# A change to a kernel

A Trainium2 kernel in Tile. Each change is traced through the code before it is run; then its result is given, and at the end why.

## The reference

~~~python
import numpy as np
def setup_inputs():
    n = 10_000_000
    num_segments = 10000
    return {
        "data": np.random.randn(n).astype(np.float32),
        "segment_ids": np.sort(np.random.randint(0, num_segments, n)),
    }
def reference(data: np.ndarray, segment_ids: np.ndarray) -> np.ndarray:
    num_segments = int(segment_ids.max()) + 1
    sums = np.zeros(num_segments, dtype=np.float32)
    counts = np.zeros(num_segments, dtype=np.float32)
    np.add.at(sums, segment_ids, data)
    np.add.at(counts, segment_ids, 1)
    return sums / np.maximum(counts, 1)
import numpy as _np_drawn
_drawn = setup_inputs
def setup_inputs():
    _np_drawn.random.seed(111897659)
    return _drawn()
~~~

## The kernel

This version passes the check below. Parts that the changes do not touch are left out, as marked.

~~~python
from collections import defaultdict
from contextlib import ExitStack
import concourse.bass as bass
import concourse.tile as tile
from concourse import bass_utils, mybir
from concourse.masks import make_identity
from concourse._compat import with_exitstack
FP32 = mybir.dt.float32
BF16 = mybir.dt.bfloat16
I32 = mybir.dt.int32
I64 = mybir.dt.int64
ALU = mybir.AluOpType
ACT = mybir.ActivationFunctionType
AX = mybir.AxisListType
P = 128
D = 78125
L = 875
S = 175
K = L // S
NR = 90
LAST = D - (NR - 1) * L
TAIL = LAST - S
W = S
WO = 232
HO = WO // 2
E = 20
NX = NR + E
FAR = float(1 << 18)
EVENS = list(range(0, 45, 2))
ODDS = list(range(1, 45, 2))
NE, NOD = len(EVENS), len(ODDS)
LEAD = 5
ORDER = EVENS[:LEAD]
for _i in range(NOD):
    ORDER.append(ODDS[_i])
    ORDER += EVENS[LEAD + _i : LEAD + _i + 1]
# ... lines 37 to 103 stand in the diff
ND = 2 * SHIFT + 1
NT1 = 91
M1 = 7
R1 = 8 * M1 - 2
R2 = NR + 4
RM = 74
LATE = list(range(RM, NR, 4))[5 - LEAD :]
RE = 84
C1, CA, C2 = 31, 67, 48
class Later(Exception):
    pass
def general_path(tc, pool, ppool, data, segment_ids, out2d, ramp):
    nc = tc.nc
    CH, U = 125, 5
    HI, LO = 79, 128
    data_p = data.rearrange("(p d) -> p d", p=P)
    ids_p = segment_ids.rearrange("(p d) -> p d", p=P)
    acc = pool.tile([HI, 2 * LO], FP32, name="g_acc")
    nc.vector.memset(acc, 0.0)
    with tc.For_i(0, D, CH) as c:
        i64 = pool.tile([P, CH], I64, name="g_i64")
        dat = pool.tile([P, CH], FP32, name="g_dat")
        part = pool.tile([P, CH], I32, name="g_part")
        hi = pool.tile([P, CH], FP32, name="g_hi")
        lo = pool.tile([P, CH], FP32, name="g_lo")
        nc.sync.dma_start(out=i64, in_=ids_p[:, bass.ds(c, CH)])
        nc.sync.dma_start(out=dat, in_=data_p[:, bass.ds(c, CH)])
        low = i64.bitcast(I32)[:, 0 : 2 * CH : 2]
        nc.vector.tensor_scalar(
            out=part, in0=low, scalar1=7, scalar2=None, op0=ALU.arith_shift_right
        )
        nc.vector.tensor_copy(out=hi, in_=part)
        nc.vector.tensor_scalar(
            out=part, in0=low, scalar1=LO - 1, scalar2=None, op0=ALU.bitwise_and
        )
        nc.vector.tensor_copy(out=lo, in_=part)
        with tc.For_i(0, CH, U) as j:
            prod = ppool.tile([HI, 2 * LO], FP32, name="g_prod")
            for u in range(U):
                oh = pool.tile([P, HI], FP32, name="g_oh")
                ol = pool.tile([P, 2 * LO], FP32, name="g_ol")
                at = bass.ds(j + u, 1)
                nc.vector.tensor_scalar(
                    out=oh, in0=ramp[:, 0:HI], scalar1=hi[:, at], scalar2=None, op0=ALU.is_equal
                )
                nc.vector.tensor_scalar(
                    out=ol[:, 0:LO], in0=ramp[:, 0:LO], scalar1=lo[:, at], scalar2=None, op0=ALU.is_equal
                )
                nc.vector.tensor_scalar(
                    out=ol[:, LO : 2 * LO], in0=ol[:, 0:LO], scalar1=dat[:, at], scalar2=None, op0=ALU.mult
                )
                nc.tensor.matmul(out=prod, lhsT=oh, rhs=ol, start=u == 0, stop=u == U - 1)
            nc.vector.tensor_add(out=acc, in0=acc, in1=prod)
    cnt = pool.tile([HI, LO], FP32, name="g_cnt")
    nc.vector.tensor_scalar(out=cnt, in0=acc[:, 0:LO], scalar1=1.0, scalar2=None, op0=ALU.max)
    nc.vector.reciprocal(out=cnt, in_=cnt)
    nc.vector.tensor_mul(out=cnt, in0=cnt, in1=acc[:, LO : 2 * LO])
# ... lines 161 to 164 left out
def own_outputs(t, o):
    def at(off, ap):
        return bass.AP(o.tensor, o.offset + off, ap)
    return [
# ... lines 169 to 171 left out
        (t[7:120:8, 78:NO], at(SHIFT + 624, [[625, 15], [1, 1]])),
# ... lines 173 to 180 left out
):
# ... lines 182 to 189 left out
    cpool = ctx.enter_context(tc.tile_pool(name="cpool", bufs=1))
    dpool = ctx.enter_context(tc.tile_pool(name="dpool", bufs=16))
    gpool = ctx.enter_context(tc.tile_pool(name="gpool", bufs=1))
    fpool = ctx.enter_context(tc.tile_pool(name="fpool", bufs=1))
    ppool = ctx.enter_context(tc.tile_pool(name="ppool", bufs=1, space=bass.MemoryType.PSUM))
# ... lines 195 to 222 left out
    def view(ap, dims):
        return bass.AP(ap.tensor, ap.offset, [list(ap.ap[0])] + dims)
    nc.scalar.activation(
        out=gt32[:, :, 0 : 2 * WO : 2], in_=view(q5[:, 0, 0:1], [[0, RING], [0, WO]]), func=ACT.Copy
# ... lines 227 to 229 left out
    nc.gpsimd.iota(wb_i[:, 0 : NR - 1], pattern=[[L, NR - 1]], base=-S, channel_multiplier=D)
    nc.gpsimd.iota(wb_i[:, NR - 1 : NR], pattern=[[0, 1]], base=(NR - 1) * L - TAIL, channel_multiplier=D)
# ... lines 232 to 234 left out
    nc.gpsimd.iota(i_i, pattern=[[1, L]], base=S, channel_multiplier=0)
# ... lines 236 to 238 left out
    nc.gpsimd.iota(rp_i[:, 0:NR], pattern=[[L, NR]], base=-S, channel_multiplier=0)
    nc.gpsimd.iota(rp_i[:, NR:NX], pattern=[[L, E]], base=D - S, channel_multiplier=0)
# ... lines 241 to 243 left out
    nc.gpsimd.iota(ur_i, pattern=[[7, NX]], base=0, channel_multiplier=0)
# ... lines 245 to 247 left out
    nc.gpsimd.iota(pc_i, pattern=[[0, 1]], base=0, channel_multiplier=1)
# ... lines 249 to 254 left out
    nc.vector.tensor_scalar(
        out=plast, in0=pc, scalar1=float(P - 1), scalar2=1.0e6, op0=ALU.is_equal, op1=ALU.mult
# ... lines 257 to 259 left out
    nc.gpsimd.iota(sp_i, pattern=[[0, 1]], base=8 * SHIFT, channel_multiplier=625)
# ... lines 261 to 271 left out
    nc.gpsimd.iota(jj_i, pattern=[[1, P]], base=0, channel_multiplier=0)
# ... lines 273 to 284 left out
    FFP = cpool.tile([P, NX + 1], FP32, name="FFP")
    FF = FFP[:, 1:]
# ... lines 287 to 301 left out
    def own(t, i, j):
        return view(t[:, 4 * i : 4 * i + 1], [[4, j - i], [1, 2]])
    def odd(t, i, j):
        return view(t[:, 4 * i + 2 : 4 * i + 3], [[4, j - i], [1, 2]])
    def each(t, r, n):
        return view(t[:, r : r + 1], [[4, n]])
    def pair(t):
        return view(t[:, 0:1], [[2, NOD], [1, 2]])
    slots, queue, made = {}, [], set()
    def mark(what, rows):
        made.update((what, r) for r in rows)
    def need(what, rows):
        if not all((what, r) in made for r in rows):
            raise Later(what, [r for r in rows if (what, r) not in made])
# ... lines 316 to 334 left out
    def limits(a, b):
# ... lines 336 to 338 left out
        def s2():
            nc.vector.tensor_scalar(
                out=NB[:, a:b], in0=BT[:, a:b], scalar1=1.0, scalar2=None, op0=ALU.not_equal
            )
            mark('NB', range(a, b))
        return [s1, s2]
    def first_look(i, j):
        last = j == NE
# ... lines 347 to 352 left out
        def s1():
            v.tensor_reduce(
                out=e(SG), in_=view(pr32[:, 4 * i, 0:1], [[8 * K, j - i], [2 * K, 2], [2, K]]), axis=AX.X, op=ALU.add
            )
        def s2():
            v.scalar_tensor_tensor(
                out=e(ST), in0=view(pr32[:, 4 * i + 1, 0:1], [[8 * K, j - i], [2 * K, 2]]), scalar=float(K),
                in1=e(SG), op0=ALU.mult, op1=ALU.subtract,
            )
        def s3():
            need('NB', rows_of(i, j, 0))
            v.scalar_tensor_tensor(
                out=e(ST), in0=e(NB), scalar=FAR, in1=e(ST), op0=ALU.mult, op1=ALU.add
            )
        def s4():
            room(2 * (j - i))
            v.scalar_tensor_tensor(
                out=e(IDX), in0=e(ST), scalar=float(S), in1=e(wb), op0=ALU.mult, op1=ALU.add
            )
            if last:
                c = slice(NR - 1, NR)
                v.scalar_tensor_tensor(
                    out=IDX[:, c], in0=ST[:, c], scalar=float(TAIL), in1=wb[:, c], op0=ALU.mult, op1=ALU.add
                )
            for r in rows_of(i, j, 0):
                gather(r, W)
        def s5():
            v.scalar_tensor_tensor(
                out=e(YY), in0=e(ST), scalar=float(K + 1), in1=e(SG), op0=ALU.mult, op1=ALU.add
            )
            if last:
                v.tensor_scalar(
                    out=tl, in0=ST[:, NR - 1 : NR], scalar1=-1.0, scalar2=float(TAIL - S),
                    op0=ALU.add, op1=ALU.mult,
                )
        return [s0, s1, l2, s2, s3, s4, s5]
    def add_ids(r):
# ... lines 390 to 392 left out
        w = W if r % 4 < 2 else WO
        nc.scalar.activation(
            out=junk_a[:, 0:w], in_=gt32[:, slots[r], 0 : 2 * w : 2], func=ACT.Copy,
            accum_out=GS[:, r : r + 1],
        )
    def second_look(i, j):
        def s1():
            e = lambda t: own(t, i, j)
            need('GS', rows_of(i, j, 0))
            mark('KK', rows_of(i, j, 0))
            nc.vector.scalar_tensor_tensor(
                out=e(KK), in0=e(YY), scalar=float(S // K), in1=e(GS), op0=ALU.mult, op1=ALU.subtract
            )
            if j == NE:
                nc.vector.tensor_add(out=KK[:, NR - 1 : NR], in0=KK[:, NR - 1 : NR], in1=tl)
        return [s1]
    def prepare(i, j):
        def s1():
# ... lines 411 to 415 left out
            e.tensor_scalar(
                out=own(LN, i, j), in0=own(NB, i, j), scalar1=-1024.0 * FAR, scalar2=-3.0 * L,
                op0=ALU.mult, op1=ALU.add,
            )
            e.tensor_scalar(
                out=o(FB), in0=o(NB), scalar1=128.0 * FAR, scalar2=float(L - HO), op0=ALU.mult, op1=ALU.add
# ... lines 422 to 424 left out
            e.tensor_scalar(
                out=o(WV), in0=view(pr32[:, 4 * i + 2, 0:1], [[8 * K, n], [2 * K, 2]]),
                scalar1=float(WO), scalar2=float(WO), op0=ALU.mult, op1=ALU.add,
# ... lines 428 to 430 left out
    def bridge(i, j):
# ... lines 432 to 442 left out
        def s2():
            v.scalar_tensor_tensor(
                out=LL[:, i:j], in0=each(LK, 4 * i + 1, n), scalar=float(L), in1=each(LK, 4 * i, n),
                op0=ALU.add, op1=ALU.max,
            )
# ... lines 448 to 451 left out
        def s4():
            v.scalar_tensor_tensor(
                out=DD[:, i:j], in0=SM[:, i:j], scalar=-4.0, in1=DD[:, i:j], op0=ALU.add, op1=ALU.mult
            )
        def s5():
            v.scalar_tensor_tensor(
                out=each(CC, 4 * i + 2, n), in0=DD[:, i:j], scalar=-1.0 / 6.0, in1=LL[:, i:j],
                op0=ALU.mult, op1=ALU.add,
            )
            v.scalar_tensor_tensor(
                out=each(CC, 4 * i + 3, n), in0=DD[:, i:j], scalar=1.0 / 6.0, in1=RR[:, i:j],
                op0=ALU.mult, op1=ALU.add,
# ... lines 464 to 475 left out
        return [s1, s2, s3, s4, s5, s6, s7, s8]
    def bridged(i, j):
        def s1():
            need('GS', rows_of(i, j, 2))
            mark('KK', rows_of(i, j, 2))
            nc.vector.tensor_sub(out=odd(KK, i, j), in0=odd(ZV, i, j), in1=odd(GS, i, j))
        return [s1]
    def hits():
        def s1():
# ... lines 485 to 487 left out
            e.tensor_scalar(
                out=pair(uu), in0=view(pr32[:, 2, 0:1], [[8 * K, NOD], [2 * K, 2]]), scalar1=float(WO),
                scalar2=float(HO), op0=ALU.mult, op1=ALU.add,
            )
            e.tensor_tensor(out=pair(uu), in0=pair(uu), in1=o(GS), op=ALU.subtract)
            e.tensor_tensor(out=uu, in0=uu, in1=uu, op=ALU.mult)
            e.tensor_scalar(out=uu, in0=uu, scalar1=(HO - 0.5) ** 2, scalar2=None, op0=ALU.is_gt)
            mark('bad', [0])
            e.tensor_tensor(out=pair(bad[:, 2 * NX + 8 :]), in0=pair(uu), in1=o(BT), op=ALU.mult)
        return [s1]
    def total(t):
        n = min(2 * L, D - 2 * t * L)
        mark('T', [2 * t, 2 * t + 1])
        nc.scalar.activation(
            out=junk_a[:, 0:n], in_=tiles[t][:, 0:n], func=ACT.Copy, accum_out=T[:, 2 * t : 2 * t + 1]
        )
    def split(r):
        need('KK', [r])
        mark('A', [r])
        n = min(L, D - r * L)
        d = tiles[r // 2][:, (r % 2) * L : (r % 2) * L + n]
        nc.vector.scalar_tensor_tensor(
            out=junk_v[:, 0:n], in0=iota[:, 0:n], scalar=KK[:, r : r + 1], in1=d,
            op0=ALU.is_ge if r % 2 else ALU.is_lt, op1=ALU.mult,
            accum_out=(B if r % 2 else A)[:, r : r + 1],
        )
    def middles(a, b, w=2):
        n = len(range(a, b, w))
        def odd(t):
            return view(t[:, a + 1 : a + 2], [[w, n]])
        def even(t):
            return view(t[:, a : a + 1], [[w, n]])
        def s1():
            need('A', [*range(a, b, w), *range(a + 1, b, w)])
            need('T', range(a, b, w))
            nc.vector.tensor_sub(out=odd(A), in0=even(T), in1=even(A))
        def s2():
            nc.vector.tensor_sub(out=odd(A), in0=odd(A), in1=odd(B))
            mark('M', [*range(a, b, w), *range(a + 1, b, w)])
        return [s1, s2]
    base1 = cpool.tile([P, 1], FP32, name="base1")
    delta = cpool.tile([P, 1], FP32, name="delta")
    dm = cpool.tile([P, ND], FP32, name="dm")
    KEY = cpool.tile([P, NX + PAD], FP32, name="KEY")
    RB = cpool.tile([P, R2], FP32, name="RB")
    RX = cpool.tile([P, E], FP32, name="RX")
    PS = cpool.tile([P, R2 + 1], FP32, name="PS")
    PX = cpool.tile([P, E + 1], FP32, name="PX")
    MX = cpool.tile([P, E], FP32, name="MX")
    XX = cpool.tile([P, NX], FP32, name="XX")
    RF = cpool.tile([P, NX + PAD], FP32, name="RF")
    sel = cpool.tile([P, NT1 // 7, 7, 8], FP32, name="sel")
    tab = cpool.tile([P, NT1], FP32, name="tab")
    tax = cpool.tile([P, NT1], FP32, name="tax")
    DG = cpool.tile([P, ND, P], FP32, name="DG")
    acc = ppool.tile([P, NO], FP32, name="acc")
    KL = cpool.tile([P, R2 - R1], FP32, name="KL")
    pa = cpool.tile([P, CA - C1, RM - R1], FP32, name="pa")
    xa = cpool.tile([P, CA - C1, RM - R1], FP32, name="xa")
    pb = cpool.tile([P, NO - C2, R2 - RM], FP32, name="pb")
# ... lines 548 to 554 stand in the diff
    OUT = cpool.tile([P, NO], FP32, name="OUT")
    nc.vector.memset(RF, 0.0)
    bad = cpool.tile([P, 2 * NX + 8 + 2 * NOD], FP32, name="bad")
    for t in (tab, tax, add, nbw, bad):
        shape = [[0, n] for _, n in list(t.ap)[1:]]
        nc.scalar.activation(out=t, in_=view(q5[:, 0, 0:1], shape), func=ACT.Copy)
    nc.vector.memset(PS[:, 0:1], 0.0)
    nc.vector.memset(PX[:, 0:1], 0.0)
    nc.gpsimd.memset(KEY, -1000.0)
    j1 = cpool.tile([P, NX], FP32, name="j1")
    j2 = cpool.tile([P, NX], FP32, name="j2")
    jb = cpool.tile([P, 4], FP32, name="jb")
    vx = cpool.tile([P, 1], FP32, name="vx")
    bads = cpool.tile([P, 1], FP32, name="bads")
    badi = cpool.tile([P, 1], I32, name="badi")
    ext = ppool.tile([P, 5 * E + 1], FP32, name="ext")
    badp = ppool.tile([P, 1], FP32, name="badp")
    def windows(ap, m0, m1):
        return view(ap[:, 8 * m0 : 8 * m0 + 1], [[8, m1 - m0], [1, 7], [1, 8]])
    def positions(a, b):
        need('NB', range(a, b))
        mark('Q', range(a, b))
        nc.vector.scalar_tensor_tensor(
            out=QQ[:, a:b], in0=NB[:, a:b], scalar=-512.0 * FAR, in1=rp[:, a:b], op0=ALU.mult, op1=ALU.add
        )
    def extend():
        def s1():
            for f in middles(0, E):
                f()
            nc.vector.tensor_copy(out=V[:, 0 : E + 1], in_=VI[:, 0 : E + 1])
        def s2():
            need('KK', range(E))
            need('NB', range(E))
            need('M', range(E))
            mark('KK', range(NR, NX))
            sh = ident[:, 1 : P + 1]
            nc.tensor.matmul(
                out=ext[:, 0 : 5 * E], lhsT=sh, rhs=q5[:, :, PAD : PAD + E], start=True, stop=True
            )
            nc.tensor.matmul(
                out=ext[:, 5 * E : 5 * E + 1], lhsT=sh, rhs=V[:, E : E + 1], start=True, stop=True
            )
        def s3():
            mark('V', [0])
            nc.vector.tensor_copy(
                out=q5[:, :, PAD + NR : PAD + NX],
# ... lines 601 to 610 left out
        return [s1, s2, s3, s4, s5]
    def keys(a, b):
# ... lines 613 to 617 left out
        def s2():
            need('V', [] if b <= NR else [0])
            need('VI', range(a, b) if b <= NR else [])
            need('base1', [0])
            v = VI[:, a:b] if b <= NR else V[:, a:b]
            nc.vector.tensor_scalar(
                out=KEY[:, PAD + a : PAD + b], in0=v, scalar1=base1[:, 0:1], scalar2=None, op0=ALU.subtract
            )
            mark('KEY', range(a, b))
            if a == 0:
                nc.vector.tensor_sub(out=delta, in0=sp, in1=base1)
# ... lines 629 to 637 left out
        return [s1, s2, s3, s4]
    def checked(c):
        e = nc.vector
        e.scalar_tensor_tensor(
            out=bad[:, c], in0=j2[:, c], scalar=21.75 * 21.75, in1=BT[:, c], op0=ALU.is_gt, op1=ALU.mult
        )
    def tracks(c):
        nc.vector.scalar_tensor_tensor(
            out=j1[:, c], in0=KEY[:, PAD + c.start : PAD + c.stop], scalar=-8.0, in1=ur[:, c],
            op0=ALU.mult, op1=ALU.add,
        )
    def check():
        v = nc.vector
        c = 2 * NX
        def s1():
            need('KEY', [*range(RC), *range(NR, NX)])
            need('NB', [*range(RC), *range(NR, NX)])
# ... lines 655 to 659 left out
        def s2():
            v.tensor_mul(out=j2, in0=j1, in1=j1)
            v.tensor_sub(out=jb[:, 1:2], in0=V[:, R2 : R2 + 1], in1=V[:, NR : NR + 1])
        def s3():
            checked(slice(0, RC))
# ... lines 665 to 667 left out
        def s4():
            checked(slice(NR, NX))
            v.scalar_tensor_tensor(
                out=bad[:, c : c + 1], in0=pc, scalar=0.0, in1=jb[:, 0:1], op0=ALU.is_equal, op1=ALU.mult
# ... lines 672 to 687 left out
        return [s1, s2, s3, s4, s5, s6]
    def recheck():
        v = nc.vector
        c = 2 * NX
        x = slice(RC, RE)
        def s1():
            need('KEY', range(RC, RE))
# ... lines 695 to 697 left out
        def s2():
            v.tensor_mul(out=j2[:, x], in0=j1[:, x], in1=j1[:, x])
        def s3():
            v.scalar_tensor_tensor(
                out=bad[:, NX:c], in0=BT[:, 0:NX], scalar=-1.0, in1=BT[:, 0:NX], op0=ALU.add, op1=ALU.mult
            )
        def s5():
            mark('bad', [4])
            checked(x)
        return [s1, s2, s3, s5]
    def bounds():
        v = nc.vector
        c = 2 * NX
        def s1():
            need('VI', [RM])
            v.scalar_tensor_tensor(
                out=bad[:, c + 6 : c + 7], in0=sp, scalar=float(C2), in1=VI[:, RM : RM + 1],
                op0=ALU.add, op1=ALU.is_gt,
            )
        def s2():
            need('VI', [RM - 1])
            v.scalar_tensor_tensor(
                out=bad[:, c + 7 : c + 8], in0=sp, scalar=float(CA), in1=VI[:, RM - 1 : RM],
                op0=ALU.add, op1=ALU.is_le,
            )
            mark('bad', [5])
        return [s1, s2]
    def sentinel():
        m = NR * K + 1 - NPR
        nc.scalar.activation(
            out=pr_flat.bitcast(I32)[:, 2 * NPR : 2 * (NPR + m)].rearrange("p (a b) -> p a b", b=2),
            in_=view(snt32[:, 0:1], [[0, m], [1, 2]]), func=ACT.Copy,
        )
    def first_outputs():
        need('tab', [0])
        nc.sync.dma_start(out=out2d[0:SHIFT, :].rearrange("n u -> u n"), in_=tab[0:1, 0:SHIFT])
    def values():
        need('bad', [2])
        verdict_reg.append(nc.values_load(badi[0:1, 0:1], min_val=0, max_val=1))
    def verdict():
        def s1():
            need('bad', [0, 1, 4, 5])
            nc.scalar.activation(out=junk_a[:, 0 : 2 * NX + 8 + 2 * NOD], in_=bad, func=ACT.Copy, accum_out=bads)
            mark('bad', [3])
            nc.tensor.matmul(out=badp, lhsT=ones, rhs=bads, start=True, stop=True)
        def s2():
            need('bad', [3])
            mark('bad', [2])
            nc.vector.tensor_scalar(out=badi, in0=badp, scalar1=0.0, scalar2=None, op0=ALU.not_equal)
        return [s1, s2]
    def counts(a, b):
        n = b - a
        ps = fpool.tile([P, n], FP32, name="ps")
        ct = fpool.tile([P, n], FP32, name="ct")
        def s1():
            need('KK', range(a, b))
            need('Q', range(a, b))
            nc.vector.tensor_add(out=ps, in0=KK[:, a:b], in1=QQ[:, a:b])
        def s2():
            nc.vector.tensor_tensor_scan(
                out=PS[:, a + 1 : b + 1], data0=ps, data1=ps, initial=PS[:, a : a + 1],
                op0=ALU.max, op1=ALU.max,
            )
            need('PS', range(0, a))
            mark('PS', range(a, b))
        def s3():
            nc.vector.tensor_sub(out=ct, in0=ps, in1=PS[:, a:b])
        def s4():
            nc.vector.reciprocal(out=ct, in_=ct)
        def s5():
            c = min(b, NR)
            need('RF', [NR] if c < b else [])
            mark('RB', range(a, b))
            nc.vector.tensor_mul(out=RB[:, a:c], in0=BT[:, a:c], in1=ct[:, 0 : c - a])
            if c < b:
                nc.vector.tensor_mul(out=RB[:, c:b], in0=MX[:, 0 : b - c], in1=ct[:, c - a : n])
        return [s1, s2, s3, s4, s5]
    def sums(a, b, weigh=True):
        m1, m2 = middles(a, min(b, NR))
        def s2():
            need('M', range(max(a - 1, 0), min(b, NR)))
            nc.vector.tensor_add(out=XX[:, a:b], in0=A[:, a:b], in1=q5[:, 4, PAD + a - 1 : PAD + b - 1])
        def s3():
            nc.vector.tensor_tensor_scan(
                out=FF[:, a:b], data0=NBP[:, a:b], data1=XX[:, a:b], initial=FFP[:, a : a + 1],
                op0=ALU.mult, op1=ALU.add,
            )
            need('FF', range(0, a))
            mark('FF', range(a, b))
        def s4():
            need('RB', range(a, b))
            mark('RF', range(a, b))
            nc.vector.tensor_mul(out=RF[:, PAD + a : PAD + b], in0=FF[:, a:b], in1=RB[:, a:b])
        return [m1, m2, s2, s3, s4] if weigh else [m1, m2, s2, s3]
    def ext_rows():
        ps = fpool.tile([P, E], FP32, name="psx")
        bp = fpool.tile([P, E], FP32, name="bpx")
        ct = fpool.tile([P, E], FP32, name="ctx")
        x = slice(NR, NX)
        v = nc.vector
        def s1():
            need('V', [0])
            need('NB', range(NR, NX))
            v.tensor_add(out=ps, in0=rp[:, x], in1=KK[:, x])
            v.tensor_add(out=XX[:, x], in0=A[:, x], in1=q5[:, 4, PAD + NR - 1 : PAD + NX - 1])
        def s2():
            v.tensor_mul(out=bp, in0=ps, in1=BT[:, x])
            v.tensor_tensor_scan(
                out=FF[:, x], data0=NBP[:, x], data1=XX[:, x], initial=FFP[:, 0:1], op0=ALU.mult, op1=ALU.add
            )
        def s3():
            v.tensor_tensor_scan(
                out=PX[:, 1 : E + 1], data0=bp, data1=bp, initial=PX[:, 0:1], op0=ALU.max, op1=ALU.max
            )
        def s4():
            v.tensor_sub(out=ct, in0=ps, in1=PX[:, 0:E])
        def s5():
            v.tensor_scalar(out=ct, in0=ct, scalar1=1.0, scalar2=None, op0=ALU.max)
            v.scalar_tensor_tensor(
                out=MX, in0=PX[:, 0:E], scalar=0.0, in1=BT[:, x], op0=ALU.is_gt, op1=ALU.mult
            )
        def s6():
            v.reciprocal(out=ct, in_=ct)
        def s7():
            v.tensor_mul(out=RX, in0=ct, in1=MX)
        def s8():
            mark('RF', range(NR, NX))
            v.tensor_mul(out=RF[:, PAD + NR : PAD + NX], in0=FF[:, x], in1=RX)
            v.scalar_tensor_tensor(
                out=MX, in0=PX[:, 0:E], scalar=0.0, in1=BT[:, x], op0=ALU.is_equal, op1=ALU.mult
            )
        return [s1, s2, s3, s4, s5, s6, s7, s8]
    def select(m0, m1):
        def s1():
            if m1 * 8 > R1 + 2:
                need('KEY', range(NR, NX))
            else:
                need('KEY', range(max(8 * m0 - PAD, 0), 8 * m1 + 8 - 2 - PAD - 2))
            mark('SEL', range(m0, m1))
            nc.vector.tensor_tensor(
                out=sel[:, m0:m1], in0=windows(KEY, m0, m1),
                in1=view(jj[:, 7 * m0 : 7 * m0 + 1], [[7, m1 - m0], [1, 7], [0, 8]]), op=ALU.is_equal,
            )
        return [s1]
    def table(m0, m1, t):
        def s1():
# ... lines 844 to 848 left out
            nc.vector.tensor_tensor(
                out=sel[:, m0:m1], in0=sel[:, m0:m1], in1=windows(RF, m0, m1), op=ALU.mult
            )
        def s2():
            mark('tab' if t is tab else 'tax', range(m0, m1))
            nc.vector.tensor_reduce(
                out=t[:, 7 * m0 : 7 * m1].rearrange("p (m k) -> p m k", k=7), in_=sel[:, m0:m1],
                axis=AX.X, op=ALU.add,
            )
        return [s1, s2]
    T1, CE = 7 * M1, 7 * M1 - ND + 1
    def diags():
        def one(d):
            def f():
                need('dm', [0])
                mark('DG', [d])
                nc.scalar.activation(out=DG[:, d, :], in_=ident[:, 0:P], func=ACT.Copy, scale=dm[:, d : d + 1])
            return f
        return [one(d) for d in range(ND)]
    def place(c0, c1, t):
        def one(d):
            def f():
# ... lines 871 to 873 left out
                need('acc', [] if first else [0])
                mark('acc', [0])
                a, b = (0, NO) if first else (c0, c1)
                nc.tensor.matmul(
                    out=acc[:, a:b], lhsT=DG[:, d, :], rhs=t[:, a + d : b + d], start=first, stop=False
                )
                mark('place', [(t is tab, d)])
            return f
        return [one(d) for d in range(ND)]
    def pick(e, o, c0, n, a, b):
        w = b - a
        def s1():
            c = min(b, NR)
            need('VI', range(a, c))
            need('V', [0] if c < b else [])
            e.tensor_scalar(
                out=KL[:, a - R1 : c - R1], in0=VI[:, a:c], scalar1=sp[:, 0:1], scalar2=None, op0=ALU.subtract
            )
            if c < b:
                e.tensor_scalar(
                    out=KL[:, c - R1 : b - R1], in0=V[:, c:b], scalar1=sp[:, 0:1], scalar2=None,
                    op0=ALU.subtract,
                )
        def s2():
            mark('pick', range(a, b))
            k, j = view(KL[:, a - R1 : a - R1 + 1], [[0, n], [1, w]]), view(jj[:, c0 : c0 + 1], [[1, n], [0, w]])
            if e is nc.vector:
                e.tensor_tensor(out=o, in0=k, in1=j, op=ALU.is_equal)
            else:
                e.tensor_tensor(out=o, in0=k, in1=j, op=ALU.subtract)
                e.tensor_scalar(out=o, in0=o, scalar1=0.0, scalar2=None, op0=ALU.is_equal)
        return [s1, s2]
    def spread(a, b):
        def s1():
            need('FF', range(a, b))
            need('RB', range(a, b))
            nc.vector.tensor_mul(out=RG[:, a:b], in0=FF[:, a:b], in1=RB[:, a:b])
            mark('RG', [0])
        def part(k):
            def f():
                need('RG', [0])
                need('pick', range(a, b))
                need('place', [(i, d) for i in (False, True) for d in range(ND)])
                r = a + k
                nc.scalar.activation(
                    out=xa[:, :, k], in_=pa[:, :, k], func=ACT.Copy, scale=RG[:, r : r + 1]
                )
                nc.tensor.matmul(
                    out=acc[:, C1:CA], lhsT=ident[:, 0:P], rhs=xa[:, :, k], start=False, stop=r == b - 1
                )
                if r == b - 1:
                    mark('acc', [1])
            return f
        return [s1], [part(k) for k in range(b - a)]
    def copied():
# ... lines 929 to 935 stand in the diff
    def back(t):
        return view(t[:, NC - 1, NW - 1 : NW], [[-1, NC * NW]])
    def spans():
        def s1():
            need('NB', range(RM, R2))
            nc.gpsimd.tensor_copy(
                out=nbw[:, :, 0 : NW - 1], in_=view(NB[:, RM : RM + 1], [[0, NC], [1, NW - 1]])
            )
        return [s1]
    def weights():
        def s1():
            e = nc.gpsimd
            need('pick', range(RM, R2))
            need('RB', range(RM, R2))
            need('NB', range(RM, R2))
            e.tensor_tensor(out=pb, in0=pb, in1=view(RB[:, RM : RM + 1], [[0, NC], [1, NW]]), op=ALU.mult)
        def s2():
            nc.vector.tensor_tensor_scan(
                out=back(gg), data0=back(nbw), data1=back(pb),
                initial=PX[:, 0:1], op0=ALU.mult, op1=ALU.add,
            )
        def s3():
            e = nc.gpsimd
            n = len(LATE)
            at = lambda k: view(gg[:, 0, LATE[0] - RM + k : LATE[0] - RM + k + 1], [[NW, NC], [4, n]])
            e.tensor_tensor(out=ga, in0=at(0), in1=at(1), op=ALU.subtract)
            e.tensor_tensor(out=gb, in0=at(2), in1=at(1), op=ALU.subtract)
            mark('G', [0])
        return [s1, s2, s3]
    def base():
        m = middles(RM + 2, NR, 4) + (middles(RM, LATE[0], 4) if LATE[0] > RM else [])
        x = slice(RM, R2)
        def s3():
            need('M', [*range(RM + 2, NR, 4), *range(RM, LATE[0], 4)])
            need('M', [RM - 1])
            assert not any((k, r) in made for k in 'AM' for r in LATE)
            nc.vector.tensor_add(out=XX[:, x], in0=A[:, x], in1=q5[:, 4, PAD + RM - 1 : PAD + R2 - 1])
        def s4():
            need('FF', [RM - 1])
            nc.vector.scalar_tensor_tensor(
                out=XX[:, RM : RM + 1], in0=NB[:, RM - 1 : RM], scalar=FF[:, RM - 1 : RM], in1=XX[:, RM : RM + 1],
                op0=ALU.mult, op1=ALU.add,
            )
# ... lines 979 to 986 stand in the diff
            nc.vector.tensor_reduce(out=most, in_=add, axis=AX.X, op=ALU.add)
# ... lines 988 to 994 stand in the diff
                if t == 1:
                    nc.scalar.activation(out=add[:, :, o + t], in_=weight, func=ACT.Copy, scale=k)
                else:
                    nc.gpsimd.tensor_scalar(
                        out=add[:, :, o + t], in0=weight, scalar1=k, scalar2=None, op0=ALU.mult
                    )
                mark('late', [(i, t)])
            return f
        return [
            product(A[:, r : r + 1], ga[:, :, i], 0), product(T[:, r : r + 1], gg[:, :, r + 1 - RM], 1),
            product(B[:, r + 1 : r + 2], gb[:, :, i], 2),
        ]
    def end(k, weight, to):
        def f():
            need('base', [0])
            nc.vector.scalar_tensor_tensor(out=to, in0=weight, scalar=k, in1=most, op0=ALU.mult, op1=ALU.add)
        return f
    def ends():
        i = len(LATE) - 1
        r = LATE[i]
        return [
            end(A[:, r : r + 1], ga[:, :, i], most), end(T[:, r : r + 1], gg[:, :, r + 1 - RM], most),
            end(B[:, r + 1 : r + 2], gb[:, :, i], OUT[:, C2:NO]),
        ]
    def finish():
        for i, (src, dst) in enumerate(own_outputs(OUT, out2d[0:1, :])):
            (nc.scalar if i % 2 else nc.sync).dma_start(out=dst, in_=src)
        with tc.If(verdict_reg[0] > 0):
            general_path(tc, fpool, ppool, data, segment_ids, out2d, jj)
    NT = NE + NOD
    nc.vector.memset(snt32[:, 0:1], NSEG)
    nc.vector.memset(snt32[:, 1:2], 0)
    after = defaultdict(list)
    chains = []
    def put(r, every, steps):
        chains.append(r)
        for i, f in enumerate(steps):
            after[r + (i // every if every > 0 else -every * i)].append((len(chains), f))
    def run(todo):
        held, rest = set(), []
        for c, f in todo:
            if c in held:
                rest.append((c, f))
                continue
            try:
                f()
            except Later:
                held.add(c)
                rest.append((c, f))
        return rest
    def mixed(p, q):
        out = []
        for i in range(max(len(p), len(q))):
            out += p[i : i + 1] + q[i : i + 1]
        return out
    verdict_reg = []
    assert 8 * (H1 - 1) + 12 <= Q1
    sums_at = defaultdict(list)
    def plan(rows, lo, hi):
        n = hi - lo + 1
        for k, r in enumerate(rows):
            sums_at[lo + k * n // len(rows)].append(r)
    for g, (i, j) in enumerate(GROUPS):
        if g < HEAD:
            put(-1, 99, first_look(i, j))
    head = len(after[-1])
    put(-1, 99, second_look(*GROUPS[0]))
    for g, (i, j) in enumerate(GROUPS):
        look, pace, early, adds, second, cross, pace2, crossed, close = PLAN[g]
        o0, o1 = max(i - 1, 0), j - 1
        if g >= HEAD:
# ... lines 1066 to 1079 stand in the diff
    put(*POS["keys"], keys(0, 48))
    put(*POS["keysx"], keys(NR, NX)[1:2] + select(M1, NT1 // 7))
    put(*POS["diags"], diags())
    put(*POS["taxes"], table(M1, NT1 // 7, tax))
    put(*POS["place0"], place(CE, NO, tax))
    put(*POS["counts0"], counts(0, Q1))
    put(*POS["sums0"], sums(0, Q1) + select(0, H1) + table(0, H1, tab))
    put(*POS["head"], [first_outputs])
    put(*POS["keys1"], keys(48, 72)[1:])
    put(*POS["counts1"], counts(Q1, R1))
    put(*POS["sums1"], mixed(sums(Q1, R1), select(H1, M1)) + table(H1, M1, tab))
    put(*POS["place"], place(0, T1, tab))
    put(*POS["keys2"], mixed(keys(72, RE)[1:], pick(nc.vector, pa, C1, CA - C1, R1, RM)))
    put(*POS["check"], check())
    put(*POS["pick"], pick(nc.gpsimd, pb, C2, NO - C2, RM, R2))
    put(*POS["recheck"], recheck())
    put(*POS["bounds"], bounds())
    put(*POS["spans"], spans())
    put(*POS["last"], [lambda: positions(RE, NR)])
    put(*POS["counts2"], counts(R1, RM))
    put(*POS["hits"], hits())
    put(*POS["sums2"], sums(R1, RM, False))
    p, q = spread(R1, RM)
    put(*POS["spread2"], p)
    put(*POS["spread3"], q)
    put(*POS["copied"], copied())
    put(*POS["drain"], [drained])
# ... lines 1107 to 1116 stand in the diff
        put(s, 99, [p, q])
        put(max(s, AT[r] + 2), 99, [u])
# ... lines 1119 to 1124 stand in the diff
    pieces += [(load_mids, (i, min(i + 6, NOD)), at(i + 1) - 0.1) for i in range(4, NOD, 6)]
    pieces += [(load_mids, (0, 4), 0.4)]
    pieces.sort(key=lambda p: p[2])
    totals_at = defaultdict(list)
    for s in range(0, NR, 2):
        totals_at[s if s < TS else max(TS, s - TL)].append(SEQ[s] // 2)
    late_sums, late_steps = [], []
    pnext = 0
    nt = 0
    for s in range(-60, NR):
        while pnext < len(pieces) and pieces[pnext][2] <= s + X_DATA:
            f, a, _ = pieces[pnext]
            f(*a)
            pnext += 1
        while nt < NT and 2 * nt <= s + X_DATA:
            load_data(ORDER[nt])
            nt += 1
        if s == -X_DATA:
            nc.scalar.dma_start(
                out=snt[0 : P - 1, :],
                in_=segment_ids[D : N].rearrange("(p d) -> p d", d=D)[:, 0:1],
            )
        if s == -1:
            late_steps = run(after[s][:head])
        if s >= -1:
            late_sums = run(late_sums + [(0, lambda r=r: add_ids(r)) for r in sums_at[s]])
        if s == -1:
            late_steps = run(late_steps + after[s][head:])
        if s >= 0:
            for t in totals_at[s]:
                total(t)
            split(SEQ[s])
            late_steps = run(late_steps + after[s])
    assert not late_sums and not late_steps
    finish()
_INS = ['data', 'segment_ids']
_OUTS = [((10000,), 'float32')]
def kernel(**inputs):
    import numpy as _np
    import concourse.bacc as _bacc
    import concourse.tile as _tile
    from concourse import mybir as _mybir
    from concourse.bass_utils import run_bass_kernel_spmd as _run
    nc = _bacc.Bacc("TRN2", target_bir_lowering=False, num_devices=1)
    arrays, args = {}, []
    for name in _INS:
        a = _np.ascontiguousarray(inputs[name])
# ... lines 1172 to 1183 left out
~~~

## The check

Each version is built for the chip and then run in the instruction-level simulator with its race detector on. The run must end, and the outputs must be finite and agree with the reference within bounds. A version can fail by a data race, a semaphore race, a deadlock, NaN or inf, wrong values, a read of memory that it has not written, or a refusal by the build. The simulator fills memory that was never written with NaN and refuses most reads of bytes that still belong to an earlier tile. Tile gives a tile its slot at its first write; tiles of one tag take their slots in the order in which the code first writes them, while other ready work may be reordered; a deadlock over slots is found when the kernel is built.

## Change 1, to the kernel above

~~~diff
--- before.py
+++ after.py
@@ -37,67 +37,71 @@
 SEQ = [2 * t + k for t in ORDER for k in (0, 1)]
 AT = {r: s for s, r in enumerate(SEQ)}
 GROUPS = [(0, 1), (1, 3), (3, 6), (6, 9), (9, 12), (12, 15), (15, 18), (18, 21), (21, 23)]
-X_PIECE = 26
-Y_PIECE = 0
-X_DATA = 32
+X_PIECE = 24
+Y_PIECE = 0.75
+X_DATA = 26
 PLAN = [
-    (-7, 99, -21, -39, -32, -20, 3, 8, -11),
-    (-9, 2, 0, 0, 1, 3, 2, 9, 9),
-    (0, 99, 3, 4, 4, 3, 2, 11, 16),
-    (1, 2, 9, 4, 6, 18, 3, 27, 27),
-    (9, 99, 10, 23, 22, 29, 99, 36, 41),
-    (20, 1, 28, 30, 35, 41, 2, 50, 53),
-    (35, 3, 38, 48, 46, 44, 2, 61, 65),
-    (46, 99, 47, 53, 58, 56, 1, 72, 76),
-    (51, 99, 66, 68, 70, 70, 99, 77, 81),
+    (2, 99, 7, -11, 1, -6, 99, 13, 2),
+    (-2, 1, -1, 0, 0, 3, 2, 9, 9),
+    (-1, 99, 3, 3, 4, 4, 2, 10, 17),
+    (1, 2, 13, 5, 10, 18, 99, 28, 28),
+    (8, 2, 22, 21, 24, 29, 99, 37, 41),
+    (21, 2, 28, 31, 32, 40, 3, 52, 52),
+    (33, 2, 41, 43, 47, 52, 3, 59, 64),
+    (46, 2, 47, 53, 56, 57, 1, 69, 74),
+    (55, 3, 65, 66, 68, 69, 99, 76, 81),
 ]
 POS = {
-    "extend": (39, 2),
-    "ext_rows": (34, -2),
-    "keys": (40, 99),
-    "keysx": (24, 3),
-    "taxes": (36, 2),
-    "counts0": (24, 2),
-    "sums0": (58, 1),
-    "head": (54, 2),
-    "keys1": (43, 2),
-    "counts1": (23, 3),
-    "sums1": (62, 2),
-    "place": (25, 2),
-    "keys2": (45, -2),
-    "check": (50, 99),
-    "pick": (72, -2),
-    "last": (53, 1),
-    "counts2": (76, 3),
-    "hits": (88, 2),
-    "sums2": (76, 2),
-    "spread2": (56, 1),
-    "counts3": (56, 3),
-    "verdict": (70, 99),
-    "verdict1": (87, -2),
-    "values": (89, -2),
-    "weights": (82, 4),
-    "base": (66, 1),
-    "base2": (83, 1),
-    "late": (77, 99),
-    "place0": (58, 1),
-    "recheck": (70, 1),
-    "spans": (74, -2),
-    "total": (61, 1),
-    "diags": (22, 99),
-    "copied": (60, 2),
-    "bounds": (62, 2),
-    "spread3": (63, 99),
+    "extend": (30, 1),
+    "ext_rows": (45, 99),
+    "keys": (35, 99),
+    "keysx": (40, 2),
+    "taxes": (50, -2),
+    "counts0": (50, 2),
+    "sums0": (61, 1),
+    "head": (72, 99),
+    "keys1": (51, 3),
+    "counts1": (54, 1),
+    "sums1": (63, 1),
+    "place": (71, 1),
+    "keys2": (60, 3),
+    "check": (61, -2),
+    "pick": (77, 2),
+    "last": (77, 2),
+    "counts2": (76, 1),
+    "hits": (82, -2),
+    "sums2": (79, 2),
+    "spread2": (81, 1),
+    "counts3": (81, 3),
+    "verdict": (86, -2),
+    "verdict1": (87, 1),
+    "values": (89, 2),
+    "weights": (82, 1),
+    "base": (81, 99),
+    "base2": (85, 1),
+    "late": (87, -2),
+    "place0": (72, 1),
+    "recheck": (80, 1),
+    "diags": (38, 1),
+    "spread3": (81, 4),
+    "copied": (86, 1),
+    "bounds": (70, 1),
+    "spans": (74, 3),
+    "total": (88, 99),
     "drain": (80, 1),
     "sentinel": (9, 1),
+    "scan": (83, 4),
 }
 HEAD = 2
-EARLY = 9
+LOOK2 = 8
+EACH = 0
+EARLY = 3
 Q1 = 44
 H1 = 5
-TS = 81
-TL = 11
-RC = 72
+TS = 80
+TL = 4
+RC = 48
+HALVES = 2
 RING = 18
 NO = 79
 SHIFT = 6
@@ -548,7 +552,8 @@
     gg = cpool.tile([P, NO - C2, R2 - RM], FP32, name="gg")
     ga = cpool.tile([P, NO - C2, len(LATE)], FP32, name="ga")
     gb = cpool.tile([P, NO - C2, len(LATE)], FP32, name="gb")
-    add = cpool.tile([P, NO - C2, R2 - RM + 1 + 3 * (len(LATE) - 1)], FP32, name="add")
+    NA = (R2 - RM) >> HALVES
+    add = cpool.tile([P, NO - C2, NA + 1 + 3 * (len(LATE) - 1)], FP32, name="add")
     most = cpool.tile([P, NO - C2], FP32, name="most")
     nbw = cpool.tile([P, NO - C2, R2 - RM], FP32, name="nbw")
     RG = cpool.tile([P, R2], FP32, name="RG")
@@ -929,7 +934,7 @@
         def s1():
             need('acc', [1])
             mark('halves', [0])
-            nc.scalar.activation(out=add[:, :, NW], in_=acc[:, C2:NO], func=ACT.Copy)
+            nc.scalar.activation(out=add[:, :, NA], in_=acc[:, C2:NO], func=ACT.Copy)
             nc.scalar.activation(out=OUT[:, 0:C2], in_=acc[:, 0:C2], func=ACT.Copy)
         return [s1]
     NW, NC = R2 - RM, NO - C2
@@ -979,8 +984,14 @@
         def s5():
             need('G', [0])
             nc.gpsimd.tensor_tensor(
-                out=add[:, :, 0:NW], in0=gg, in1=view(XX[:, RM : RM + 1], [[0, NC], [1, NW]]), op=ALU.mult
-            )
+                out=pb, in0=gg, in1=view(XX[:, RM : RM + 1], [[0, NC], [1, NW]]), op=ALU.mult
+            )
+            w = NW
+            for k in range(HALVES):
+                h = (w + 1) // 2
+                o = add[:, :, 0 : w - h] if k == HALVES - 1 else pb[:, :, 0 : w - h]
+                nc.gpsimd.tensor_tensor(out=o, in0=pb[:, :, 0 : w - h], in1=pb[:, :, h:w], op=ALU.add)
+                w = h
         def s6():
             need('halves', [0])
             need('late', [(i, t) for i in range(len(LATE) - 1) for t in range(3)])
@@ -988,7 +999,7 @@
             mark('base', [0])
         return m + [s3, s4, s5, s6]
     def late(i):
-        r, o = LATE[i], NW + 1 + 3 * i
+        r, o = LATE[i], NA + 1 + 3 * i
         def product(k, weight, t):
             def f():
                 need('G', [0])
@@ -1066,14 +1077,18 @@
             put(look, pace, first_look(i, j))
         if g:
             plan(rows_of(i, j, 0), adds, second)
-            put(second, 1, second_look(i, j))
+            put(max(second, min(cross, AT[4 * i] - 1)) if g <= LOOK2 else second, 1, second_look(i, j))
         else:
             plan(rows_of(i, j, 0), -1, -1)
         if o0 < o1:
             put(early, 99, prepare(o0, o1))
             put(cross, pace2, bridge(o0, o1))
             plan(rows_of(o0, o1, 2), crossed, close)
-            put(close, 1, bridged(o0, o1))
+            if g <= EACH:
+                for t in range(o0, o1):
+                    put(max(close, AT[4 * t + 2] - 1), 1, bridged(t, t + 1))
+            else:
+                put(max(close, AT[4 * o0 + 2] - 1) if g <= LOOK2 else close, 1, bridged(o0, o1))
     put(*POS["sentinel"], [sentinel])
     put(*POS["extend"], extend())
     put(*POS["ext_rows"], ext_rows())
@@ -1107,10 +1122,11 @@
     put(*POS["counts3"], counts(RM, R2))
     put(*POS["verdict"], verdict()[:1])
     put(*POS["verdict1"], verdict()[1:])
-    put(*POS["weights"], weights())
+    p = weights()
+    put(*POS["weights"], p[:1])
+    put(*POS["scan"], p[1:])
     put(*POS["base"], base()[:-3])
     put(*POS["base2"], base()[-3:-1])
-    put(*POS["values"], [values])
     for i, r in enumerate(LATE[:-1]):
         p, q, u = late(i)
         s = max(AT[r] + 1, POS["late"][0])
@@ -1119,6 +1135,7 @@
     put(*POS["total"], base()[-1:])
     put(NR - 2, 99, ends()[:2])
     put(NR - 1, 99, ends()[2:])
+    put(NR - 1, 99, [values])
     assert max(after) <= NR - 1
     at = lambda i: max(AT[4 * i] - X_PIECE, 0.5 + (i - 1) * Y_PIECE) if i else -99
     pieces = [(load_probes, (i,), at(i)) for i in range(NE)]
~~~

### Trace

Step 1. The hunks, in order.
- Constants: X_PIECE, Y_PIECE and X_DATA move the loads; PLAN and POS move nearly every step; "scan" is new; LOOK2=8, EACH=0, EARLY=3, TS=80, TL=4, RC=48, HALVES=2.
- `add`: last dimension goes from NW+1+3*(len(LATE)-1) to NA+1+3*(len(LATE)-1).
- `copied`: the PSUM `acc` columns C2:NO go to `add[:, :, NA]`.
- `base` s5: the product goes into `pb`, then is folded twice, the last fold into `add`.
- `late`: the column offset uses NA.
- Group loop: second_look and bridged get positions with max/min over AT.
- Tail: `weights()` is split into two chains, "weights" for s1 and "scan" for s2 and s3; the put of `values` moves behind `ends()[2:]` and stays at 89, which is NR-1.

Step 2. Sizes. R2 = 94, RM = 74, so NW = 20; NC = 79-48 = 31; LATE = [74, 78, 82, 86]. NA = 20>>2 = 5, and `add` is [128, 31, 15]. First fold: w=20, h=10, output pb[0:10] from pb[0:10] and pb[10:20]. Second fold: w=10, h=5, output add[0:5] from pb[0:5] and pb[5:10]. The first output coincides exactly with in0 and is disjoint from in1. `copied` fills column 5, and `late` fills 6+3i+t, which is 6 to 14. All 15 columns that `tensor_reduce` reads have a writer. The operands are FP32 tiles in SBUF on GpSimd, with no PSUM among them, and each partition stays with its own core.

Step 3. Positions. EVENS[t] for t >= 5 sits at place 2t-4, so AT[4t] = 4t-8; for t < 5 it is 2t. ODDS[i] sits at place 5+2i for i <= 18, so AT[4i+2] = 10+4i. The evens run out after i=17, so ODDS[19], [20], [21] are at places 42, 43, 44: AT[78]=84, AT[82]=86, AT[86]=88. AT[74]=82 and AT[88]=80.

Step 4. Does `split(SEQ[s])`, called outside any try, always find KK? Own rows: g=1 at max(0, min(3,1)) = 1, first use 2. g=2 at 4, use 6. g=3 at 15, use 16. g=4 at 27, use 28. g=5 at 39, use 40. g=6 at 51, use 52. g=7 at 57, use 64. g=8 at 69, use 76. Bridged rows: g=1 at 9 for 10, g=2 at 17 for 18, g=3 at 29 for 30, g=4 at 41 for 42, g=5 at 53 for 54, g=6 at 65 for 66, g=7 at 77 for 78. For g=8 the group is (21,23), o0=20, o1=22; the put is max(81, AT[82]-1) = 85, in time for 86. Every planned add_ids row comes no later than its consumer. The splits are served.

Step 5. Data tiles. At s, loads reach place (s+26)/2, which is 13 ahead of the current one, with 16 buffers; the slot reused was last read about three places earlier. Totals pulled to 80 read places 41 and 42, loaded by s=58. That closes.

Step 6. `base` asserts that no LATE row is marked A or M when s3 runs. It is put at 81 with pace 99. Row 89 is split at 81 before `run`, T for tile 44 is made at 80, and M for row 73 comes from sums2 at 79 (row 71 is split at 79, before the steps run). s3 therefore runs at 81, before row 74 at 82. The assertion holds.

Step 7. Who now waits on the g=8 bridged step? `mark('KK', rows_of(i, j, 2))` in bridged is the printed place that marks rows 82, 83, 86, 87, and it now runs at 85. `counts(RM, R2)` is put at 81 and opens with `need('KK', range(a, b))` for 74 to 93. It raises Later at 81, 82, 83 and 84. At 85 the held list is run before after[85], so it fails once more, and only then does bridged run. counts3 goes through at 86, where `mark('RB', range(a, b))` happens.

Step 8. What reads RB? weights s1, put at 82, has `need('RB', range(RM, R2))`. It is held until 86, where it follows counts3 in the held list.

Step 9. Is the scan held with it? `run` holds by chain number: `held.add(c)`. `put(*POS["weights"], p[:1])` and `put(*POS["scan"], p[1:])` are two chains. s2 is just `nc.vector.tensor_tensor_scan(out=back(gg), data0=back(nbw), data1=back(pb), ...)`, with no need at all. Hence s2 runs at s=83, together with s3, which marks G. That is three positions before s1 multiplies `pb` by RB.

Step 10. What does `pb` hold at 83? `pick(nc.gpsimd, pb, ...)` is put at 77 and leaves 0 or 1 there; `nbw` comes from spans at 74 plus the zero fill. The memory is written and finite, provided that pick's VI and V marks are in place by then; the lines that mark VI are left out. Tile tracks dependencies in the order in which the instructions are traced, so the scan is ordered after pick, and the later multiply is ordered after the scan. There is no race and no cycle, merely the wrong program order.

Step 11. Consequence. `gg` is the run of the selection without the factor RB = 1/count. ga and gb are differences of that gg. At 86 weights s1 scales pb, and base s5 then overwrites pb with `gg` times XX. The scaled pb is never read. Columns C2 to NO of OUT, 31 of 79 per partition, receive sums rather than means for whatever part of them goes through gg. With 10,000,000 values over 10,000 segments the count is about 1000, so those outputs are about a thousand times too large.

Step 12. Might the fallback repair it? `general_path` runs only if `bad` is nonzero. The printed tests that feed `bad` look at KEY, BT, GS, VI and sp, none at RB or gg. Some of the tests are left out, but the printed ones do not see this fault.

Step 13. The remaining tail. place0 ends at 84 and place by then; the spread3 parts finish at 85 and `copied` runs at 86. The last late product is at 88, before total and `ends()[:2]`; `ends()[2:]` and `values` run at 89, the latter needing bad[2] from verdict1 at 87 or 88. All chains can drain, so the closing `assert not late_sums and not late_steps` is met. `8 * (H1 - 1) + 12` is 44, equal to Q1.

Step 14. Weighing. The folding, the new column layout and the split timing all close. One fault stands: moving the g=8 bridged step to 85 pushes counts3 and weights s1 to 86, while the separated scan, which has no guard, goes out at 83. It is certain in the traced order, gives finite numbers and no disorder between engines. The forecast is wrong values, the unprinted marks being the remaining doubt.

Verdict before the run: it gives wrong values (chance of passing: 10 in 100).

### Result

The version gave wrong values.

~~~text
output 0 (10000,): relative error 5.555e+02 (under 2e-2 is asked for); farthest at (3125,): -160.72061157226562 for -0.0879463404417038
~~~

## Trying a fix

Step 9 names the fault: the unguarded `scan` chain runs s2 at 83, while weights s1 waits until 86. The message's -160.72 against -0.0879 at (3125,) is about 1827 times too large; the missing `RB` also carries the `BT` mask, so rows without a boundary likely add.

~~~diff
--- before.py
+++ after.py
@@ -955,5 +955,7 @@
             need('NB', range(RM, R2))
             e.tensor_tensor(out=pb, in0=pb, in1=view(RB[:, RM : RM + 1], [[0, NC], [1, NW]]), op=ALU.mult)
-        def s2():
+            mark('weighed', [0])
+        def s2():
+            need('weighed', [0])
             nc.vector.tensor_tensor_scan(
                 out=back(gg), data0=back(nbw), data1=back(pb),
~~~

The scan chain is now held at 83 to 85 and runs at 86, after `counts3` and the multiply in the same held list. G is marked there, before base s5 in `after[86]` and the late products at 87, so every consumer is still served and s5 overwrites `pb` only after the scan has read it. The risk is a left-out assertion about timing, or a second wrong value that this error hid; neither shows in the printed lines. Chance of passing: 90 in 100.

The patched version passed the check.

The pass confirms the cause and that one guard is enough; the patched version was not run on a chip. The patch cures the fault: the scan reads `pb` after the multiply by `RB`. It gives up the scan's place at 83, with `G` now marked at 86. The forecast's "late products at 87" is off for one, the third of row 82, at 88. Another place, not run: `LOOK2 = 7` would return the last `bridged` to 81.

## Why change 1 failed

`run` holds back only later steps of the chain that raised `Later`, so once a step may be held past the position of a step in another chain, positions no longer order the two, and that order needs a `mark` and a `need`. Before the change `weights()` was put as one chain, and a held s1 held the scan too. `counts3`, put at 56, was held until 82, since the last `bridged` ran at 81, but it stood before weights s1 in the list for 82. By the code, a chip would execute the same wrong arithmetic: the order is in the program, not a checker objection.

The trace in hindsight. Steps 7 to 10 decided it, and the pass of the patched version bears them out.

Step 11 is false in "receive sums rather than means" and "about a thousand times too large". `RB` also carries `BT`, so the results are not plain segment sums, and the one reported output is off by more than a count near 1000.

Step 10 rested on left-out lines for the VI marks, and Step 12 on left-out tests. The finite but wrong output shows that the fallback did not repair this.

To carry over. When one step chain is split into separately scheduled chains, check that each later part has its own guard for what the earlier part writes, or that the earlier part cannot be held past it, since holding back one chain no longer delays the other. Expand every factor of a skipped operand before predicting the size of the error.
